# A change to a kernel

A Trainium2 kernel in raw Bass. Each change is traced through the code before it is run; then its result is given, and at the end why.

## The inputs

From the reference program:

~~~python
D_MODEL = 1024
BATCH = 1
SEQ = 256
DEPTH = 2
HEAD_DIM = 64
MIX_WIDTH = D_MODEL
DIFF_WIDTH = MIX_WIDTH // 2
MOBA_WIDTH = MIX_WIDTH - DIFF_WIDTH
DIFF_HEADS = DIFF_WIDTH // (2 * HEAD_DIM)
DIFF_V_DIM = 2 * HEAD_DIM
MOBA_HEADS = MOBA_WIDTH // HEAD_DIM
PROJ_WIDTH = 3 * DIFF_WIDTH + 3 * MOBA_WIDTH
N_BIAS_HEADS = DIFF_HEADS + MOBA_HEADS
D_FF = ((8 * D_MODEL // 3 + 127) // 128) * 128
CONV_WIDTH = 3
DIFF_Q_BLOCK = 128
MOBA_BLOCK = 256
MOBA_TOPK = 3
MOBA_Q_CHUNK = 64
REL_BUCKETS = 32
REL_MAX_EXACT = REL_BUCKETS // 2
REL_MAX_DISTANCE = 1024
NORM_EPS = 1e-6
N_HEADS = 8
HEAD_DIM_2 = 128
D_ATTN = N_HEADS * HEAD_DIM_2
Q_BLOCK = 128
FORGET_BIAS = 2.0
D_RNN = D_MODEL
N_RNN_BLOCKS = 16
RNN_BLOCK = D_RNN // N_RNN_BLOCKS
CONV_WIDTH_2 = 4
LRU_C = 8.0
D_FF_2 = 2816
N_IN = 3 * D_ATTN + N_HEADS + 2 * D_RNN + 2 * D_MODEL
_drawn_inputs = setup_inputs
def setup_inputs(seed=0):
    out = dict(first_inputs(seed))
    for name, value in second_inputs(seed + 1).items():
        if name != "x":
            out[name + "_2"] = value
    return out
def setup_inputs(seed=0):
    import zlib
    import numpy as np
    out = dict(_drawn_inputs(seed))
    spreads = {}
    factors = {'ln_attn_g': 3.287,
     'qk_norm_g': 4.87,
     'diff_subln_g': 5.6,
     'ln_ffn_g': 4.079,
     'conv_b': 3.971,
     'ffn1_norm_2': 5.185,
     'mix_norm_2': 4.953,
     'q_norm_2': 8.0,
     'k_norm_2': 8.0,
     'conv_b_2': 3.241,
     'lru_b_a_2': 8.0,
     'lru_b_x_2': 8.0,
     'ffn2_norm_2': 5.849}
    for name, (base, spread) in spreads.items():
        noise = np.random.default_rng([zlib.crc32(name.encode()), seed]).standard_normal(out[name].shape)
        drawn = base * np.exp(spread * noise) if base else spread * noise
        out[name] = __import__('jax').numpy.asarray(drawn.astype(out[name].dtype))
    for name, factor in factors.items():
        out[name] = (out[name] * factor).astype(out[name].dtype)
    return out
~~~

## The kernel

This version passes the check below. Parts that the changes do not touch are left out, as marked.

~~~python
import math
from contextlib import ExitStack
import concourse.bass as bass
from concourse import mybir
F32 = mybir.dt.float32
F32R = mybir.dt.float32r
BF16 = mybir.dt.bfloat16
ALU = mybir.AluOpType
ACT = mybir.ActivationFunctionType
AX_X = mybir.AxisListType.X
P = 128
LAYERS = 2
SEQ = 256
TB = SEQ // P
D = 1024
KT = D // P
# ... lines 17 to 19 left out
CW = 512
STEPS = 6
# ... lines 22 to 27 left out
BIAS_HEADS = 12
HD1 = 64
HD2 = 128
# ... lines 31 to 35 left out
U_FFN, U_WIN, U_WOUT, U_MIX = 33, 12, 4, 40
# ... lines 37 to 45 left out
K_ID, K_TRI, K_ONEU, K_MASK, K_N = 0, 128, 256, 512, 768
# ... lines 47 to 54 left out
        self.eng, self.sem, self.n = eng, sem, 0
    def link(self, ins):
        self.n += 1
        ins.then_inc(self.sem, 1)
        return self.n
    def wait(self, n=None):
        self.eng.wait_ge(self.sem, self.n if n is None else n)
# ... lines 62 to 66 left out
def build_program(nc, a, out):
    with ExitStack() as ctx:
        def sb(name, shape, dt=F32):
            return ctx.enter_context(nc.sbuf_tensor(name, shape, dt))
        def sem(name):
            return ctx.enter_context(nc.semaphore(name))
# ... lines 73 to 77 left out
        y_hi, y_lo = sb("y_hi", [P, KT, SEQ], F32R), sb("y_lo", [P, KT, SEQ], F32R)
# ... lines 79 to 81 left out
        tmp = sb("tmp", [P, 3072])
        t4 = sb("t4", [P, 1024])
# ... lines 84 to 92 left out
        eps = sb("eps", [P, 1])
        neglam = sb("neglam", [P, LAYERS])
        ss = sb("ss", [P, TB])
        std = sb("std", [P, TB])
        rstd = sb("rstd", [P, TB])
        gss = sb("gss", [P, 16])
        gstd = sb("gstd", [P, 16])
        grstd = sb("grstd", [P, 16])
        warm = sb("warm", [1, 4])
# ... lines 102 to 107 stand in the diff
        ident, tri = cst[:, K_ID:K_ID + P], cst[:, K_TRI:K_TRI + P]
        one_u = cst[:, K_ONEU:K_ONEU + 256]
        mask = cst[:, K_MASK:K_MASK + 256]
        bias = big[:, 0:3 * D].rearrange("p (h k) -> p h k", h=BIAS_HEADS)
# ... lines 112 to 122 left out
        def staged(n):
            return stage[:, 1024 * (n % 2):1024 * (n % 2 + 1)].rearrange("p (t c) -> p t c", t=TB)
        sq = t4[:, :].rearrange("p (t c) -> p t c", t=TB)
# ... lines 126 to 129 left out
        xr_t = v_flat.rearrange("p (t s) -> p t s", t=KT)
# ... lines 131 to 137 stand in the diff
        part_sum = stage[:, :].rearrange("p (t c) -> p t c", t=TB)
        sig = big[:, 2 * D:3 * D].rearrange("p (t c) -> p t c", t=TB)
        prow = tmp[:, 0:1024].rearrange("p (n l c) -> p n l c", n=4, l=LAYERS)
# ... lines 141 to 145 left out
        by_key = nc.dram_tensor("by_key", (LAYERS, H2, 384), F32, kind="Internal").ap()
        bank = [ctx.enter_context(nc.psum_tensor(f"bank{i}", [P, 512], F32)) for i in range(8)]
        A, B, C, E = 0, 2, 4, 6
        raw_full = [sem(f"raw_full{s}") for s in range(NS)]
        hi_ready, lo_ready, part_done = sem("hi_ready"), sem("lo_ready"), sem("part_done")
        half_done = sem("half_done")
        x_ready, turned_x, rh_hi, rh_ready = sem("x_ready"), sem("turned_x"), sem("rh_hi"), sem("rh_ready")
        ss_ready, rstd_ready = sem("ss_ready"), sem("rstd_ready")
        silu_ready, prod_ready, turned_g = sem("silu_ready"), sem("prod_ready"), sem("turned_g")
        g_hi_ready, g_ready = sem("g_hi_ready"), sem("g_ready")
# ... lines 156 to 171 stand in the diff
            sem("f_done"), sem("f_staged"), sem("f_turned"), sem("f_abs"), sem("f_exp"), sem("f_ready"), sem("f_summed"), sem("f_copied"),
            sem("decay_ready"))
        st_by_key, ld_decay = sem("st_by_key"), [sem(f"ld_decay{n}") for n in range(3)]
        gate_in, sig_ready, part_ready, merged_ready, turned_m, m_hi, m_ready = (
            sem("gate_in"), sem("sig_ready"), sem("part_ready"), sem("merged_ready"), sem("turned_m"), sem("m_hi"),
            sem("m_ready"))
        side_loaded, gates_loaded, lin_cleared = sem("side_loaded"), sem("gates_loaded"), sem("lin_cleared")
# ... lines 179 to 203 left out
        def pair_at(where, p):
            block, layer = where
            return 8 * layer + p if block == 1 else 8 * LAYERS + 4 * layer + p
# ... lines 207 to 218 left out
            return ((block, layer + 1) if layer + 1 < LAYERS or block == 2 else (2, 0)), 0
# ... lines 220 to 225 stand in the diff
            return bank[x_banks(where, n)[k % 4]][:, SEQ * (k // 4):SEQ * (k // 4) + SEQ]
        def acc(t, c):
            return bank[C + 2 * c + t]
# ... lines 229 to 232 left out
        def _(sp):
            sp.dma_start(ident, a["const_main"][:, K_ID:K_ID + P]).then_inc(ld_ident, 16)
# ... lines 235 to 375 left out
        def _(pe):
            def three(out_, lh, ll, rh, rl, start, stop):
                pe.matmul(out_, lh, rh, start=start, stop=False, skip_group_check=True)
                pe.matmul(out_, lh, rl, start=False, stop=False, skip_group_check=True)
# ... lines 380 to 386 stand in the diff
                    if ready is not None and t == 0:
                        pe.wait_ge(rh_ready, ready + k + 1)
# ... lines 389 to 397 left out
                    mm.then_inc(part_done, 1)
# ... lines 399 to 404 stand in the diff
                    for kk in range(4):
                        mm = tile(1, kk)
# ... lines 407 to 630 left out
            def turn_staged(n, ready, at, banks):
                pe.wait_ge(ready, at)
                src = staged(n)
                for b in range(2):
                    for i in range(2):
                        for t in range(TB):
                            c = (2 * b + i) * P
                            mm = pe.transpose(bank[banks + b][:, i * SEQ + t * P:i * SEQ + (t + 1) * P],
                                              src[:, t, c:c + P], ident)
                    mm.then_inc(turned_q, 1)
            def scores(where, p):
# ... lines 642 to 651 left out
                for m in range(2):
# ... lines 653 to 659 left out
                    pe.matmul(s[:, 0:256], qk[r, qt, 128:256], qk[r, kt, 0:256], start=True, stop=True,
                              skip_group_check=True)
                    mm = pe.matmul(s[:, 256:384], qk[r, qt, 0:128], qk[r, kt, 0:128], start=True, stop=True,
                                   skip_group_check=True)
# ... lines 664 to 681 stand in the diff
                pe.wait_ge(pt_ready, pair_at(where, 3) + 1)
                for t in range(TB):
                    for p in range(4):
                        o = bank[A + t][:, p * P:(p + 1) * P]
                        pr = probs_d[:, p, :]
                        if t == 0:
                            mm = pe.matmul(o, pr[:, 0:128], v[:, 0, p * P:(p + 1) * P], start=(p == 0), stop=True,
                                           skip_group_check=True)
                        else:
                            pe.matmul(o, pr[:, 128:256], v[:, 0, p * P:(p + 1) * P], start=(p == 0), stop=False,
                                      skip_group_check=True)
                            mm = pe.matmul(o, pr[:, 256:384], v[:, 1, p * P:(p + 1) * P], start=False, stop=True,
# ... lines 694 to 700 stand in the diff
                        for t in range(TB):
                            c = (2 * b + i) * P
                            mm = pe.transpose(bank[A + b][:, i * SEQ + t * P:i * SEQ + (t + 1) * P],
                                              src[:, t, c:c + P], ident)
# ... lines 705 to 731 stand in the diff
                            pe.wait_ge(qk_ready, q0 + 2 * (c - 2) + t + 1)
                    u = u0 + (c + 2 * (n // 2) if l == 0 and c < 2 else 2 * c + n // 2)
                    quarter(u, n // 2, n % 2, (A, B)[c % 2], r_hi, r_lo,
                            KT * norm_at(where, 0) if c == 0 else None, stored)
                def out_part(n, i):
# ... lines 737 to 745 stand in the diff
                def warm(n):
# ... lines 747 to 826 left out
                part(5, 1)
# ... lines 828 to 852 stand in the diff
                turn_x(where, 1, 0)
# ... lines 854 to 858 left out
            for l in range(LAYERS):
# ... lines 860 to 900 left out
                def turned(n):
                    if n:
                        pe.wait_ge(qk_ready, 8 * LAYERS + 16 * l + 2 * n)
# ... lines 904 to 910 stand in the diff
# ... lines 911 to 1069 left out
        def _(act):
            own = Chain(act, act_own)
            A_ = nc.scalar.activation
            def hi(u, h):
                n = 2 * u + h
                if u < UNITS:
                    if n == 0:
                        act.wait_ge(ld_first, 16)
                    else:
                        act.wait_ge(raw_full[u % NS], landed(u))
                    if n >= NH:
                        act.wait_ge(part_done, n + 1 - NH)
                    A_(w_hi[:, n % NH, :], raw[:, u % NS, HALF * h:HALF * (h + 1)], ACT.Copy).then_inc(hi_ready, 1)
# ... lines 1083 to 1294 left out
            def group_std(count, hd, at):
# ... lines 1296 to 1326 stand in the diff
            loads = [(dst, src, ld_par[kind]) for kind, dst, src in param_loads(a, prow) if kind < 2]
            act.dma_start(loads[0][0], loads[0][1]).then_inc(ld_gain, 16)
            for dst, src, done in loads[1:]:
                act.dma_start(dst, src).then_inc(done, 16)
# ... lines 1331 to 1333 left out
            for l in range(LAYERS):
# ... lines 1335 to 1345 left out
                def lambda_exps():
                    if l == 0:
                        act.wait_ge(lam_sum, 1)
                        A_(lgs[:, 7, 4:8], lgs[:, 7, 0:4], ACT.Exp).then_inc(lam_exp, 1)
                def rnn_logs():
                    if l == 0:
                        act.wait_ge(lam_in, 1)
# ... lines 1353 to 1382 stand in the diff
                       ).then_inc(dn_hi, 1)
# ... lines 1384 to 1406 left out
                hi(u0 + 2, 1)
# ... lines 1408 to 1427 stand in the diff
                hi(u0 + 6, 1)
                rnn_logs()
# ... lines 1430 to 1440 stand in the diff
                hi(u0 + 8, 1)
                store(2, 1)
# ... lines 1443 to 1451 stand in the diff
                hi(u0 + 10, 1)
# ... lines 1453 to 1459 left out
                hi(u0 + 12, 1)
# ... lines 1461 to 1486 stand in the diff
                hi(u0 + 15, 1)
# ... lines 1488 to 1493 left out
            for l in range(LAYERS):
# ... lines 1495 to 1527 left out
                def stage_chunk(n, t):
                    if n == 0:
                        act.wait_ge(rstd_ready, norm_at(where, 1) + 1)
                    if n >= 2 and t == 0:
                        act.wait_ge(turned_q, q0 + 2 * (n - 2) + 2)
                    chunk_wait(u + 2 * n + 1, h + n, t)
                    A_(staged(n)[:, t, :], bank[(A, B)[n % 2] + t][:, :], ACT.Identity, scale=rstd[:, t:t + 1]
                       ).then_inc(rnn_staged, 1)
                def store(n, b):
# ... lines 1537 to 1545 left out
                    for i in range(2):
                        tile = 4 * (n // 2) + 2 * b + i
                        cb = C2_BREST + (KT if n % 2 else 0) + tile
                        last = A_((gr_t if n % 2 else xr_t)[:, tile, :], bank[E + b][:, i * SEQ:(i + 1) * SEQ],
                                  ACT.Gelu_apprx_tanh if n % 2 else ACT.Identity, bias=par2[:, l, cb:cb + 1])
                    last.then_inc(qk_ready, 1)
                def squares_of(n):
# ... lines 1553 to 1559 stand in the diff
                    act.wait_ge(f_done, l + 1)
                    if l:
                        act.wait_ge(st_by_key, 16 * l)
                    A_(sums_f[:, 0:256], bank[C][0:H2, 0:256], ACT.Copy).then_inc(f_staged, 1)
# ... lines 1564 to 1744 left out
        def _(dve):
            own = Chain(dve, dve_own)
            V = nc.vector
            def lo_part(dst, src, hi):
                return V.tensor_tensor(dst, src, hi.bitcast(F32), ALU.subtract)
            def lo(u, h):
                n = 2 * u + h
                if u < UNITS:
                    dve.wait_ge(hi_ready, n + 1)
                    lo_part(w_lo[:, n % NH, :], raw[:, u % NS, HALF * h:HALF * (h + 1)], w_hi[:, n % NH, :]
                            ).then_inc(lo_ready, 1)
# ... lines 1756 to 1777 left out
            def add(src, c, t, scale):
                for a0, n in (((0, 256), (256, 256)) if c == 0 else ((CW, CW),)):
                    V.scalar_tensor_tensor(out=x[:, t, a0:a0 + n], in0=src[:, a0 - CW * c:a0 - CW * c + n], scalar=scale,
                                           in1=x[:, t, a0:a0 + n], op0=ALU.mult, op1=ALU.add
                                           ).then_inc(x_ready, n // 256)
# ... lines 1783 to 1878 left out
            def ffn_conv(where, n, f, u0, h0):
# ... lines 1880 to 2020 left out
# ... lines 2021 to 2027 stand in the diff
                dve.wait_ge(gstd_ready, at + 1)
                own.link(V.reciprocal(grstd[:, 0:count], gstd[:, 0:count]))
                own.wait()
                src = stage[:, 1024 * (n % 2):1024 * (n % 2 + 1)].rearrange("p (g d) -> p g d", d=hd)
                V.tensor_tensor(src, src, grstd[:, 0:count].unsqueeze(2).broadcast_to([P, count, hd]), ALU.mult
                                ).then_inc(done, 1)
            def logits(where, p):
# ... lines 2035 to 2046 left out
                for m in range(2):
# ... lines 2048 to 2052 left out
                    for c, ps, ad in ((0, slice(0, 256), add_), (1, slice(256, 384), low)):
                        n = 2 * m + c
                        last = V.tensor_tensor_reduce(out=probs[:, e, m, ps], in0=bank[C + m][:, ps], in1=ad,
                                                      scale=-1.0, scalar=3e38, op0=ALU.add, op1=ALU.min,
                                                      accum_out=nmax[:, e, n:n + 1])
                last.then_inc(logits_ready, 1)
            def normalise(where, p):
                dve.wait_ge(exp_ready, pair_at(where, p) + 1)
# ... lines 2061 to 2088 stand in the diff
                last.then_inc(att_out, 1)
# ... lines 2090 to 2113 left out
            V.memset(lin_x, 0.0).then_inc(lin_cleared, 1)
# ... lines 2115 to 2120 stand in the diff
                def copy_gains():
                    if l == 0:
                        dve.wait_ge(gain_turned, 1)
                        src = bank[E + 1][:, 0:2 * P].rearrange("p (l c) -> p l c", l=LAYERS)
                        V.tensor_copy(par1[:, :, 0:KT], src[:, :, 0:KT]).then_inc(gain_ready, 1)
# ... lines 2126 to 2190 left out
                def rnn_rest():
                    if l == 0:
# ... lines 2193 to 2196 left out
                        own.link(V.tensor_scalar(par2[:, :, C2_POS:C2_POS + KT], c5, -1.0, None, ALU.mult))
                        own.wait()
# ... lines 2199 to 2209 stand in the diff
                    V.tensor_scalar(v[:, t, off:off + CW], bank[(A, B)[c % 2] + t][:, :], rstd[:, t:t + 1], None,
                                    ALU.mult).then_inc(v_ready, 1)
                def dn_low(b):
                    dve.wait_ge(dn_hi, 2 * l + b + 1)
                    V.scalar_tensor_tensor(out=y_lo[:, 2 * b:2 * b + 2, :], in0=two(A + b),
                                           scalar=par1[:, l, C1_SUB:C1_SUB + 1],
                                           in1=y_hi[:, 2 * b:2 * b + 2, :].bitcast(F32), op0=ALU.mult,
                                           op1=ALU.subtract).then_inc(dn_out, 1)
                def add_out(c, t):
                    chunk_wait(u0 + U_WIN + 2 + c, h0 + 6 + c, t)
                    add(bank[(A, B)[c] + t], c, t, 1.0)
                def low_first(k):
                    if l == 0:
                        norm_lo(where, 0, k)
                copy_gains()
# ... lines 2225 to 2264 left out
                lo(u0 + 7, 1)
# ... lines 2266 to 2272 stand in the diff
                lo(u0 + 9, 1)
                logits(where, 1)
                sums(3)
# ... lines 2276 to 2287 stand in the diff
                lo(u0 + 12, 0)
# ... lines 2289 to 2313 stand in the diff
                lo(u0 + 16, 0)
# ... lines 2315 to 2373 left out
                def stage_chunk(n, t):
                    if t == 0:
                        dve.wait_ge(turned_q, q0 + 2 * (n - 2) + 2)
                        dve.wait_ge(side_loaded, 80 * l + 80)
                    chunk_wait(u + 2 * n + 1, h + n, t)
                    V.scalar_tensor_tensor(out=staged(n)[:, t, :], in0=bank[(A, B)[n % 2] + t][:, :],
                                           scalar=rstd[:, t:t + 1], in1=bqkv[:, CW * (n - 4):CW * (n - 3)],
                                           op0=ALU.mult, op1=ALU.add).then_inc(staged_ready, 1)
# ... lines 2382 to 2385 left out
                def copy_v(c, t):
                    chunk_wait(u + 17 + 2 * c, h + 8 + c, t)
                    V.scalar_tensor_tensor(out=v[:, t, CW * c:CW * (c + 1)], in0=bank[(A, B)[c] + t][:, :],
                                           scalar=rstd[:, t:t + 1], in1=bqkv[:, 2 * D + CW * c:2 * D + CW * (c + 1)],
                                           op0=ALU.mult, op1=ALU.add).then_inc(v_ready, 1)
# ... lines 2391 to 2658 left out
~~~

## The check

Each version is built for the chip and then run in the instruction-level simulator with its race detector on. The run must end, and the outputs must be finite and agree with the reference within bounds. A version can fail by a data race, a semaphore race, a deadlock, NaN or inf, wrong values, a read of memory that it has not written, or a refusal by the build. The simulator fills memory that was never written with NaN and refuses most reads of bytes that still belong to an earlier tile. The race detector takes semaphore waits and drains, with what follows from them, as order. Queue order serves between TensorE's matmuls and transposes, except in the row-tile case below; on another engine it does not order a compute instruction's write after an earlier compute instruction's read, whatever the distance. It also counts as data races, when nothing orders them, two engines on one PSUM bank and 32-partition quadrant, reads included; two matmuls from different row tiles of one tiling mode into one bank and quadrant; and two Pool instructions in which different Q7 cores both read or both write the same 16 partitions, the cores being counted from each operand's start partition. A wait on an engine's compute instruction covers its earlier compute instructions. Most reads of SBUF or PSUM bytes last written under another tensor's name are refused, padding included.

## Change 1, to the kernel above

~~~diff
--- before.py
+++ after.py
@@ -102,6 +102,9 @@
         nmax = sb("nmax", [P, 2, 4])
         esum = sb("esum", [P, 2, 4])
         esc = sb("esc", [P, 2, 4])
+        hsum = sb("hsum", [P, 8, 4])
+        hrec = sb("hrec", [P, 8, 4])
+        rsq = sb("rsq", [P, TB, 4])
         lgs = sb("lgs", [P, 8, 16])
         lf = sb("lf", [P, TB * H2])
         sums_f = sb("sums_f", [H2, 384])
@@ -131,7 +134,7 @@
         gr_t = qk[:, 8:16, :]
         probs = tmp[:, 0:1536].rearrange("p (e m k) -> p e m k", e=2, m=2)
         probs_d = tmp[:, 1536:3072].rearrange("p (n k) -> p n k", n=4)
-        probs_t = tmp[:, 1536:2304].rearrange("p (m k) -> p m k", m=2)
+        probs_t = [tmp[:, 1536 + 768 * n:2304 + 768 * n].rearrange("p (m k) -> p m k", m=2) for n in range(2)]
         decay = [d.rearrange("p (m k) -> p m k", m=2) for d in (
             big[:, 3 * D:3 * D + 768], big[:, 3 * D + 768:3 * D + 1536], t4[:, 0:768], tmp[:, 2304:3072])]
         decay01 = big[:, 3 * D:3 * D + 1536].rearrange("p (h k) -> p h k", h=4)
@@ -156,16 +159,17 @@
         spread, factors_ready, scaled = sem("spread"), sem("factors_ready"), sem("scaled")
         conv_main, conv_done, csilu_ready, cprod_ready = (
             sem("conv_main"), sem("conv_done"), sem("csilu_ready"), sem("cprod_ready"))
+        log_ready = sem("log_ready")
         staged_ready, sq_ready, gss_ready, gstd_ready, qn_ready, turned_q, qk_ready = (
             sem("staged_ready"), sem("sq_ready"), sem("gss_ready"), sem("gstd_ready"), sem("qn_ready"),
             sem("turned_q"), sem("qk_ready"))
-        v_ready, q_staged, rnn_staged = sem("v_ready"), sem("q_staged"), sem("rnn_staged")
+        v_ready, rnn_staged = sem("v_ready"), sem("rnn_staged")
         scored, logits_ready, exp_ready, probs_ready, turned_p, pt_ready, pv_done = (
             sem("scored"), sem("logits_ready"), sem("exp_ready"), sem("probs_ready"), sem("turned_p"),
             sem("pt_ready"), sem("pv_done"))
-        att_hi, att_out = sem("att_hi"), sem("att_out")
-        pv_diff, ds_ready, dn_ready, turned_d, dn_hi, dn_out = (
-            sem("pv_diff"), sem("ds_ready"), sem("dn_ready"), sem("turned_d"), sem("dn_hi"), sem("dn_out"))
+        att_hi, att_out, ym_ready, turned_y = sem("att_hi"), sem("att_out"), sem("ym_ready"), sem("turned_y")
+        pv_diff, dn_ready, turned_d, dn_hi, dn_out = (
+            sem("pv_diff"), sem("dn_ready"), sem("turned_d"), sem("dn_hi"), sem("dn_out"))
         lru_conv, lru_lin, lru_gates, lru_m, lru_sqrt, lru_y, lru_hi, lru_done = (
             sem(f"lru_{n}") for n in ("conv", "lin", "gates", "m", "sqrt", "y", "hi", "done"))
         f_done, f_staged, f_turned, f_abs, f_exp, f_ready, f_summed, f_copied, decay_ready = (
@@ -220,6 +224,10 @@
         def att_at(where, p):
             block, layer = where
             return 4 * layer + p - 4 if block == 1 else 4 * LAYERS + 4 * layer + p
+        def probs_at(where, p):
+            return 4 * where[1] + p if where[0] == 1 else 4 * LAYERS + 4 * where[1] + p
+        def side(p, t):
+            return bank[(C, E)[p % 2] + t][:, 384:512]
         def x_banks(where, n):
             return (C, C + 1, E, E + 1) if (where[0] == 1 and n == 1) or where == (1, 0) and n == 0 else (B, B + 1, C, C + 1)
         def x_tile(where, n, k):
@@ -380,7 +388,7 @@
                 return pe.matmul(out_, ll, rh, start=False, stop=stop, skip_group_check=True)
             def nothing():
                 pass
-            def quarter(u, half, n, banks, oh, ol, ready=None, free=None):
+            def quarter(u, half, n, banks, oh, ol, ready=None, free=None, each=None):
                 def tile(t, kk):
                     k = 4 * half + kk
                     s, c = (2 * u + kk // 2) % NH, CW * (kk % 2)
@@ -399,6 +407,8 @@
                 elif n == 0:
                     pe.wait_ge(lo_ready, 2 * u + 2)
                     for kk in range(4):
+                        if each is not None:
+                            each(kk)
                         mm = tile(0, kk)
                     mm.then_inc(half_done, 1)
                 else:
@@ -664,18 +674,24 @@
                 mm.then_inc(scored, 1)
             def turn(where, p):
                 no = pair_at(where, p)
-                pe.wait_ge(probs_ready, no + 1)
-                if p:
+                if where[0] == 1 and p >= 4:
+                    pe.wait_ge(exp_ready, no + 1)
+                else:
+                    pe.wait_ge(probs_ready, probs_at(where, p) + 1)
+                if where[0] == 1 and p < 4:
+                    if p >= 2:
+                        pe.wait_ge(pt_ready, no - 1)
+                elif p:
                     pe.wait_ge(pt_ready, no)
-                if (where[0] == 1 and p > 4) or (where[0] == 2 and p):
+                if where[0] == 2 and p:
                     pe.wait_ge(att_out, att_at(where, p - 1) + 1)
                 if where[0] == 2 and p == 0:
                     pe.wait_ge(qk_ready, 8 * LAYERS + 16 * where[1] + 16)
-                maps = 1 if where[0] == 1 and p < 4 else 2
-                for m in range(maps):
+                maps = (E + p % 2,) if where[0] == 1 and p < 4 else (E, E + 1)
+                for m, b in enumerate(maps):
                     e = probs[:, p % 2, m, :]
                     for c, at in ((0, 256), (1, 0), (2, 128)):
-                        mm = pe.transpose(bank[E + m][:, 128 * c:128 * c + 128], e[:, at:at + 128], ident)
+                        mm = pe.transpose(bank[b][:, 128 * c:128 * c + 128], e[:, at:at + 128], ident)
                 mm.then_inc(turned_p, 1)
             def weigh_diff(where):
                 pe.wait_ge(v_ready, 4 * where[1] + 2)
@@ -694,7 +710,7 @@
                                            skip_group_check=True)
                     mm.then_inc(pv_diff, 1)
             def turn_diff(where):
-                pe.wait_ge(dn_ready, where[1] + 1)
+                pe.wait_ge(dn_ready, 2 * where[1] + 2)
                 src = staged(0)
                 for b in range(2):
                     for i in range(2):
@@ -705,27 +721,42 @@
                     mm.then_inc(turned_d, 1)
             def weigh(where, p):
                 pe.wait_ge(pt_ready, pair_at(where, p) + 1)
-                if where[0] == 1:
-                    pe.wait_ge(v_ready, 4 * where[1] + 4)
-                else:
-                    pe.wait_ge(v_ready, 4 * LAYERS + 4 * where[1] + 4)
+                pe.wait_ge(v_ready, 4 * LAYERS + 4 * where[1] + 4)
+                pt = probs_t[0]
                 for m in range(2):
-                    if where[0] == 1:
-                        o, c0, n = bank[E][64 * m:64 * m + 64, :], 512 + (2 * (p - 4) + m) * 64, 64
-                    else:
-                        o, c0, n = bank[E + m][:, :], (2 * p + m) * P, P
-                    pe.matmul(o[:, 0:256], v[:, 0, c0:c0 + n], probs_t[:, m, 0:256], start=True, stop=False,
+                    o, c0 = bank[E + m][:, :], (2 * p + m) * P
+                    pe.matmul(o[:, 0:256], v[:, 0, c0:c0 + P], pt[:, m, 0:256], start=True, stop=False,
                               skip_group_check=True)
-                    mm = pe.matmul(o[:, 128:256], v[:, 1, c0:c0 + n], probs_t[:, m, 256:384], start=False,
+                    mm = pe.matmul(o[:, 128:256], v[:, 1, c0:c0 + P], pt[:, m, 256:384], start=False,
                                    stop=True, skip_group_check=True)
                 mm.then_inc(pv_done, 1)
+            def weigh_heads(where, p):
+                pe.wait_ge(pt_ready, pair_at(where, p) + 1)
+                pe.wait_ge(v_ready, 4 * where[1] + 4)
+                if p >= 6:
+                    pe.wait_ge(att_out, att_at(where, p - 2) + 1)
+                pt = probs_t[p % 2]
+                for m in range(2):
+                    c0 = 512 + (2 * (p - 4) + m) * 64
+                    pe.matmul(side(p, 0)[:, 64 * m:64 * m + 64], pt[:, m, 0:128], v[:, 0, c0:c0 + 64], start=True,
+                              stop=True, skip_group_check=True)
+                    pe.matmul(side(p, 1)[:, 64 * m:64 * m + 64], pt[:, m, 128:256], v[:, 0, c0:c0 + 64], start=True,
+                              stop=False, skip_group_check=True)
+                    mm = pe.matmul(side(p, 1)[:, 64 * m:64 * m + 64], pt[:, m, 256:384], v[:, 1, c0:c0 + 64],
+                                   start=False, stop=True, skip_group_check=True)
+                mm.then_inc(pv_done, 1)
+            def turn_heads(where, p):
+                pe.wait_ge(ym_ready, 2 * att_at(where, p) + 2)
+                for t in range(TB):
+                    mm = pe.transpose(side(p, t), staged(1)[:, t, P * (p - 4):P * (p - 3)], ident)
+                mm.then_inc(turned_y, 1)
             pe.wait_ge(ld_ident, 16)
             for l in range(LAYERS):
                 where = (1, l)
                 u0 = base(where)
                 q0 = 8 * l
                 def turned(i):
-                    turn_staged(i, qn_ready, 4 * l + i + 1, (A, B)[i % 2])
+                    turn_staged(i, qn_ready, 8 * l + 2 * i + 2, (A, B)[i % 2])
                 def part(c, n):
                     def stored(t):
                         if c >= 2:
@@ -737,9 +768,10 @@
                     def y_tiles(t):
                         pe.wait_ge(dn_out, 2 * l + 2)
                         pe.wait_ge(v_ready, 4 * l + 4)
-                    if n == 2 and i == 0:
-                        pe.wait_ge(att_out, att_at(where, 7) + 1)
-                    quarter(u0 + U_WIN + n, n // 2, i, (A, B)[n % 2], y_hi, y_lo, None, y_tiles if n < 2 else None)
+                    def y_tile(kk):
+                        pe.wait_ge(att_out, att_at(where, 4 + kk) + 1)
+                    quarter(u0 + U_WIN + n, n // 2, i, (A, B)[n % 2], y_hi, y_lo, None, y_tiles if n < 2 else None,
+                            y_tile if n == 2 and i == 0 else None)
                 def first(i):
                     c, n = ((0, 0), (0, 1), (1, 0), (1, 1), (0, 2), (0, 3), (1, 2), (1, 3))[i] if l == 0 else (i // 4, i % 4)
                     part(c, n)
@@ -828,25 +860,29 @@
                 turn(where, 2)
                 scores(where, 4)
                 turn(where, 3)
+                weigh_diff(where)
                 part(5, 2)
-                weigh_diff(where)
                 scores(where, 5)
                 turn(where, 4)
                 part(5, 3)
+                turn_diff(where)
                 scores(where, 6)
-                turn_diff(where)
-                weigh(where, 4)
+                turn(where, 5)
+                weigh_heads(where, 4)
+                weigh_heads(where, 5)
                 scores(where, 7)
-                turn(where, 5)
-                weigh(where, 5)
+                turn(where, 6)
+                turn_heads(where, 4)
                 out_part(0, 0)
-                turn(where, 6)
+                turn_heads(where, 5)
+                weigh_heads(where, 6)
                 out_part(0, 1)
-                weigh(where, 6)
+                turn(where, 7)
+                turn_heads(where, 6)
                 out_part(1, 0)
-                turn(where, 7)
+                weigh_heads(where, 7)
                 out_part(1, 1)
-                weigh(where, 7)
+                turn_heads(where, 7)
                 out_part(2, 0)
                 out_part(2, 1)
                 out_part(3, 0)
@@ -904,7 +940,7 @@
                     if n < 4:
                         turn_staged(n, rnn_staged, 8 * l + 2 * n + 2, E)
                     else:
-                        turn_staged(n, qn_ready, 4 * LAYERS + 4 * l + n - 3, E)
+                        turn_staged(n, qn_ready, 8 * LAYERS + 4 * l + n - 3, E)
                 def turn_merged(c):
                     pe.wait_ge(merged_ready, 4 * l + 2 * c + 2)
                     if c == 0:
@@ -1296,31 +1332,44 @@
                 act.wait_ge(gss_ready, at + 1)
                 A_(gstd[:, 0:count], gss[:, 0:count], ACT.Sqrt, bias=eps[:, :], scale=1.0 / hd
                    ).then_inc(gstd_ready, 1)
+            def group_rstd(count, hd, at):
+                act.wait_ge(gss_ready, at + 1)
+                A_(gstd[:, 0:count], gss[:, 0:count], ACT.Ln, bias=eps[:, :], scale=1.0 / hd).then_inc(log_ready, 1)
+                act.wait_ge(log_ready, at + 1)
+                A_(gstd[:, 0:count], gstd[:, 0:count], ACT.Exp, scale=-0.5).then_inc(gstd_ready, 1)
             def exps(where, p):
                 act.wait_ge(logits_ready, pair_at(where, p) + 1)
                 e = p % 2
                 for m in range(2):
                     for c, cs in ((0, slice(0, 256)), (1, slice(256, 384))):
-                        n = 2 * m + c
+                        n, at = 2 * m + c, 2 * (1 - c) + m
+                        total = hsum[:, p, at:at + 1] if where[0] == 1 else esum[:, e, n:n + 1]
                         last = A_(probs[:, e, m, cs], probs[:, e, m, cs], ACT.Exp, bias=nmax[:, e, n:n + 1],
-                                  scale=-1.0, accum_out=esum[:, e, n:n + 1])
+                                  scale=-1.0, accum_out=total)
                 last.then_inc(exp_ready, 1)
             def copy_turned(where, p):
                 no = pair_at(where, p)
                 act.wait_ge(turned_p, no + 1)
                 if where[0] == 1 and p < 4:
-                    last = A_(probs_d[:, p, :], bank[E][:, 0:384], ACT.Copy)
+                    last = A_(probs_d[:, p, :], bank[E + p % 2][:, 0:384], ACT.Copy)
                 else:
-                    if att_at(where, p):
+                    if where[0] == 1 and p < 6:
+                        act.wait_ge(pv_diff, 2 * where[1] + 2)
+                    elif where[0] == 1:
+                        act.wait_ge(pv_done, att_at(where, p) - 1)
+                    else:
                         act.wait_ge(pv_done, att_at(where, p))
+                    pt = probs_t[p % 2 if where[0] == 1 else 0]
                     for m in range(2):
-                        last = A_(probs_t[:, m, :], bank[E + m][:, 0:384], ACT.Copy)
+                        last = A_(pt[:, m, :], bank[E + m][:, 0:384], ACT.Copy)
                 last.then_inc(pt_ready, 1)
             def att_high(where, p):
-                act.wait_ge(pv_done, att_at(where, p) + 1)
                 if where[0] == 1:
-                    last = A_(y_hi[:, p, :], bank[E][:, 0:SEQ], ACT.Copy)
+                    act.wait_ge(turned_y, att_at(where, p) + 1)
+                    for t in range(TB):
+                        last = A_(y_hi[:, p, t * P:(t + 1) * P], side(p, t), ACT.Copy)
                 else:
+                    act.wait_ge(pv_done, att_at(where, p) + 1)
                     for m in range(2):
                         last = A_(y_hi[:, 2 * p + m, :], bank[E + m][:, 0:SEQ], ACT.Copy)
                 last.then_inc(att_hi, 1)
@@ -1353,30 +1402,23 @@
                         own.link(A_(lgs[:, 1, :], lgs[:, 0, :], ACT.Exp))
                         own.wait()
                         A_(lgs[:, 2, :], lgs[:, 1, :], ACT.Ln, bias=1.0).then_inc(lam_log, 1)
-                def stage_chunk(i, t):
+                def squares_of(i, t):
                     if i == 0:
                         act.wait_ge(rstd_ready, norm_at(where, 0) + 1)
-                    if t == 0 and i >= 2:
-                        act.wait_ge(turned_q, q0 + 2 * (i - 2) + 2)
+                    if t == 0 and 5 * l + i:
+                        act.wait_ge(gss_ready, 5 * l + i)
                     chunk_wait(u0 + (2 if (l, i) == (0, 0) else 2 * i + 1), h0 + i, t)
-                    A_(staged(i)[:, t, :], bank[(A, B)[i % 2] + t][:, :], ACT.Identity, scale=rstd[:, t:t + 1]
-                       ).then_inc(q_staged, 1)
-                def squares_of(i):
-                    if 5 * l + i:
-                        act.wait_ge(gss_ready, 5 * l + i)
-                    act.wait_ge(q_staged, 8 * l + 2 * i + 2)
-                    A_(sq, staged(i), ACT.Square).then_inc(sq_ready, 1)
+                    A_(sq[:, t, :], bank[(A, B)[i % 2] + t][:, :], ACT.Square, scale=rstd[:, t:t + 1]
+                       ).then_inc(sq_ready, 1)
                 def deviations(i):
-                    group_std(16, HD1, 5 * l + i)
-                def stage_diff(t):
+                    group_rstd(16, HD1, 5 * l + i)
+                def squares_diff(t):
+                    if t == 0:
+                        act.wait_ge(gss_ready, 5 * l + 4)
                     act.wait_ge(pv_diff, 2 * l + t + 1)
-                    A_(staged(0)[:, t, :], bank[A + t][:, :], ACT.Copy).then_inc(ds_ready, 1)
-                def squares_diff():
-                    act.wait_ge(ds_ready, 2 * l + 2)
-                    act.wait_ge(gss_ready, 5 * l + 4)
-                    A_(sq, staged(0), ACT.Square).then_inc(sq_ready, 1)
+                    A_(sq[:, t, :], bank[A + t][:, :], ACT.Square).then_inc(sq_ready, 1)
                 def deviations_diff():
-                    group_std(8, HD2, 5 * l + 4)
+                    group_rstd(8, HD2, 5 * l + 4)
                 def dn_high(b):
                     act.wait_ge(turned_d, 2 * l + b + 1)
                     A_(y_hi[:, 2 * b:2 * b + 2, :], two(A + b), ACT.Identity, scale=par1[:, l, C1_SUB:C1_SUB + 1]
@@ -1408,20 +1450,19 @@
                 hi(u0 + 3, 0)
                 hi(u0 + 3, 1)
                 deviation_x(where, 0)
+                nc.scalar.preload_act_table_set("natural_log_exp_and_others")
                 hi(u0 + 4, 0)
                 hi(u0 + 4, 1)
-                stage_chunk(0, 0)
-                stage_chunk(0, 1)
-                squares_of(0)
-                stage_chunk(1, 0)
+                squares_of(0, 0)
+                squares_of(0, 1)
                 deviations(0)
                 wf_high()
                 hi(u0 + 5, 0)
                 hi(u0 + 5, 1)
                 store(0, 0)
-                stage_chunk(1, 1)
                 store(0, 1)
-                squares_of(1)
+                squares_of(1, 0)
+                squares_of(1, 1)
                 lambda_exps()
                 deviations(1)
                 hi(u0 + 6, 0)
@@ -1430,11 +1471,10 @@
                 store(1, 0)
                 store(1, 1)
                 hi(u0 + 7, 0)
-                stage_chunk(2, 0)
+                squares_of(2, 0)
                 hi(u0 + 7, 1)
                 hi(u0 + 8, 0)
-                stage_chunk(2, 1)
-                squares_of(2)
+                squares_of(2, 1)
                 deviations(2)
                 exps(where, 0)
                 store(2, 0)
@@ -1443,9 +1483,8 @@
                 hi(u0 + 9, 0)
                 hi(u0 + 9, 1)
                 hi(u0 + 10, 0)
-                stage_chunk(3, 0)
-                stage_chunk(3, 1)
-                squares_of(3)
+                squares_of(3, 0)
+                squares_of(3, 1)
                 copy_turned(where, 0)
                 deviations(3)
                 exps(where, 1)
@@ -1461,26 +1500,25 @@
                 copy_turned(where, 1)
                 copy_turned(where, 2)
                 copy_turned(where, 3)
+                squares_diff(0)
+                squares_diff(1)
                 exps(where, 4)
-                stage_diff(1)
-                stage_diff(0)
-                squares_diff()
+                deviations_diff()
                 copy_turned(where, 4)
-                deviations_diff()
                 exps(where, 5)
                 dn_high(0)
                 dn_high(1)
+                copy_turned(where, 5)
                 att_high(where, 4)
                 exps(where, 6)
-                copy_turned(where, 5)
                 hi(u0 + 13, 0)
                 hi(u0 + 13, 1)
+                copy_turned(where, 6)
+                att_high(where, 5)
                 hi(u0 + 14, 0)
-                att_high(where, 5)
-                copy_turned(where, 6)
                 exps(where, 7)
+                hi(u0 + 14, 1)
                 att_high(where, 6)
-                hi(u0 + 14, 1)
                 copy_turned(where, 7)
                 hi(u0 + 15, 0)
                 att_high(where, 7)
@@ -1553,7 +1591,7 @@
                     at = 5 * LAYERS + 4 * l + n - 4
                     act.wait_ge(staged_ready, 8 * l + 2 * (n - 4) + 2)
                     act.wait_ge(gss_ready, at)
-                    A_(sq, staged(n), ACT.Square).then_inc(sq_ready, 1)
+                    A_(sq, staged(n), ACT.Square).then_inc(sq_ready, 2)
                 def deviations(n):
                     group_std(8, HD2, 5 * LAYERS + 4 * l + n - 4)
                 def forget_copy():
@@ -2021,7 +2059,7 @@
                 lo(u0 + 34, 0)
                 lo(u0 + 34, 1)
             def head_sums(count, hd, at):
-                dve.wait_ge(sq_ready, at + 1)
+                dve.wait_ge(sq_ready, 2 * at + 2)
                 V.tensor_reduce(gss[:, 0:count], t4[:, :].rearrange("p (g d) -> p g d", d=hd), AX_X, ALU.add
                                 ).then_inc(gss_ready, 1)
             def head_scale(n, count, hd, at, done):
@@ -2061,28 +2099,45 @@
                 e = p % 2
                 own.link(V.reciprocal(esc[:, e, :], esum[:, e, :]))
                 own.wait()
-                if where[0] == 1 and p < 4:
-                    l = where[1]
-                    own.link(V.tensor_scalar(esc[:, e, 2:4], esc[:, e, 2:4], neglam[:, l:l + 1], None, ALU.mult))
+                for m in range(2):
                     for c, cs in ((0, slice(0, 256)), (1, slice(256, 384))):
-                        own.link(V.tensor_scalar(probs[:, e, 0, cs], probs[:, e, 0, cs], esc[:, e, c:c + 1], None,
-                                                 ALU.mult))
-                    own.wait()
-                    for c, cs in ((0, slice(0, 256)), (1, slice(256, 384))):
-                        last = V.scalar_tensor_tensor(out=probs[:, e, 0, cs], in0=probs[:, e, 1, cs],
-                                                      scalar=esc[:, e, 2 + c:3 + c], in1=probs[:, e, 0, cs],
-                                                      op0=ALU.mult, op1=ALU.add)
-                else:
-                    for m in range(2):
-                        for c, cs in ((0, slice(0, 256)), (1, slice(256, 384))):
-                            n = 2 * m + c
-                            last = V.tensor_scalar(probs[:, e, m, cs], probs[:, e, m, cs], esc[:, e, n:n + 1], None,
-                                                   ALU.mult)
+                        n = 2 * m + c
+                        last = V.tensor_scalar(probs[:, e, m, cs], probs[:, e, m, cs], esc[:, e, n:n + 1], None,
+                                               ALU.mult)
                 last.then_inc(probs_ready, 1)
+            def combine(where, p):
+                l, e = where[1], p % 2
+                dve.wait_ge(exp_ready, pair_at(where, p) + 1)
+                own.link(V.reciprocal(hrec[:, p, :], hsum[:, p, :]))
+                own.wait()
+                first_, second = (src[:, p, :].rearrange("p (t m) -> p m t", m=2)[:, m, :]
+                                  for m, src in ((0, hsum), (1, hrec)))
+                own.link(V.scalar_tensor_tensor(out=esc[:, e, 0:2], in0=first_, scalar=neglam[:, l:l + 1], in1=second,
+                                                op0=ALU.mult, op1=ALU.mult))
+                own.wait()
+                for t, cs in ((1, slice(0, 256)), (0, slice(256, 384))):
+                    last = V.scalar_tensor_tensor(out=probs[:, e, 0, cs], in0=probs[:, e, 1, cs],
+                                                  scalar=esc[:, e, t:t + 1], in1=probs[:, e, 0, cs],
+                                                  op0=ALU.mult, op1=ALU.add)
+                last.then_inc(probs_ready, 1)
+            def recips(where, p):
+                dve.wait_ge(exp_ready, pair_at(where, p) + 1)
+                own.link(V.reciprocal(hrec[:, p, :], hsum[:, p, :]))
+                own.wait()
+            def scale_heads(where, p):
+                dve.wait_ge(pv_done, att_at(where, p) + 1)
+                if p == 4:
+                    dve.wait_ge(turned_q, 8 * where[1] + 8)
+                for t in range(TB):
+                    V.tensor_tensor(staged(1)[:, t, P * (p - 4):P * (p - 3)].rearrange("p (m d) -> p m d", m=2),
+                                    side(p, t).rearrange("p (m d) -> p m d", m=2),
+                                    hrec[:, p, 2 * t:2 * t + 2].unsqueeze(2).broadcast_to([P, 2, HD1]), ALU.mult
+                                    ).then_inc(ym_ready, 1)
             def att_low(where, p):
                 dve.wait_ge(att_hi, att_at(where, p) + 1)
                 if where[0] == 1:
-                    last = lo_part(y_lo[:, p, :], bank[E][:, 0:SEQ], y_hi[:, p, :])
+                    for t in range(TB):
+                        last = lo_part(y_lo[:, p, t * P:(t + 1) * P], side(p, t), y_hi[:, p, t * P:(t + 1) * P])
                 else:
                     for m in range(2):
                         last = lo_part(y_lo[:, 2 * p + m, :], bank[E + m][:, 0:SEQ], y_hi[:, 2 * p + m, :])
@@ -2115,6 +2170,7 @@
             for l in range(LAYERS):
                 where = (1, l)
                 u0, h0 = base(where), half0(where)
+                q0 = 8 * l
                 def lo_first(u, h):
                     if l == 0:
                         lo(u, h)
@@ -2199,11 +2255,39 @@
                 def sums(i):
                     head_sums(16, HD1, 5 * l + i)
                 def scale(i):
-                    head_scale(i, 16, HD1, 5 * l + i, qn_ready)
+                    dve.wait_ge(gstd_ready, 5 * l + i + 1)
+                    own.link(V.tensor_tensor(grstd[:, :].rearrange("p (t g) -> p t g", t=TB),
+                                             gstd[:, :].rearrange("p (t g) -> p t g", t=TB),
+                                             rstd[:, :].unsqueeze(2).broadcast_to([P, TB, 8]), ALU.mult))
+                    own.wait()
+                    if i >= 2:
+                        dve.wait_ge(turned_q, q0 + 2 * (i - 2) + 2)
+                    for t in range(TB):
+                        V.tensor_tensor(staged(i)[:, t, :].rearrange("p (g d) -> p g d", d=HD1),
+                                        bank[(A, B)[i % 2] + t][:, :].rearrange("p (g d) -> p g d", d=HD1),
+                                        grstd[:, 8 * t:8 * t + 8].unsqueeze(2).broadcast_to([P, 8, HD1]), ALU.mult
+                                        ).then_inc(qn_ready, 1)
+                def diff_recips():
+                    return hrec[:, 0:4, :].rearrange("p h (t m) -> p m t h", m=2)[:, 0, :, :]
+                def square_recips():
+                    own.link(V.tensor_tensor(rsq[:, :, :], diff_recips(), diff_recips(), ALU.mult))
                 def sums_diff():
-                    head_sums(8, HD2, 5 * l + 4)
+                    dve.wait_ge(sq_ready, 2 * (5 * l + 4) + 2)
+                    own.link(V.tensor_reduce(gss[:, 0:8], t4[:, :].rearrange("p (g d) -> p g d", d=HD2), AX_X, ALU.add))
+                    own.wait()
+                    V.tensor_tensor(gss[:, 0:8].rearrange("p (t h) -> p t h", t=TB),
+                                    gss[:, 0:8].rearrange("p (t h) -> p t h", t=TB), rsq[:, :, :], ALU.mult
+                                    ).then_inc(gss_ready, 1)
                 def scale_diff():
-                    head_scale(0, 8, HD2, 5 * l + 4, dn_ready)
+                    dve.wait_ge(gstd_ready, 5 * l + 4 + 1)
+                    own.link(V.tensor_tensor(grstd[:, 0:8].rearrange("p (t h) -> p t h", t=TB),
+                                             gstd[:, 0:8].rearrange("p (t h) -> p t h", t=TB), diff_recips(), ALU.mult))
+                    own.wait()
+                    for t in range(TB):
+                        V.tensor_tensor(staged(0)[:, t, :].rearrange("p (h d) -> p h d", d=HD2),
+                                        bank[A + t][:, :].rearrange("p (h d) -> p h d", d=HD2),
+                                        grstd[:, 4 * t:4 * t + 4].unsqueeze(2).broadcast_to([P, 4, HD2]), ALU.mult
+                                        ).then_inc(dn_ready, 1)
                 def copy_v(c, t):
                     off = CW * (c - 4)
                     chunk_wait(u0 + 2 * c + 1, h0 + c, t)
@@ -2266,7 +2350,7 @@
                 sums(2)
                 logits(where, 0)
                 scale(2)
-                normalise(where, 0)
+                combine(where, 0)
                 lo(u0 + 8, 0)
                 lo(u0 + 8, 1)
                 lo(u0 + 9, 0)
@@ -2276,12 +2360,13 @@
                 lo(u0 + 10, 0)
                 scale(3)
                 logits(where, 2)
-                normalise(where, 1)
+                combine(where, 1)
                 logits(where, 3)
-                normalise(where, 2)
+                combine(where, 2)
                 lo(u0 + 10, 1)
                 lo(u0 + 11, 0)
-                normalise(where, 3)
+                combine(where, 3)
+                square_recips()
                 copy_v(4, 0)
                 copy_v(4, 1)
                 lo(u0 + 11, 1)
@@ -2289,25 +2374,29 @@
                 lo(u0 + 12, 1)
                 logits(where, 4)
                 copy_v(5, 0)
-                normalise(where, 4)
+                recips(where, 4)
+                copy_v(5, 1)
                 logits(where, 5)
                 sums_diff()
                 scale_diff()
-                copy_v(5, 1)
+                recips(where, 5)
                 logits(where, 6)
-                normalise(where, 5)
-                att_low(where, 4)
+                scale_heads(where, 4)
                 dn_low(0)
                 dn_low(1)
-                normalise(where, 6)
+                scale_heads(where, 5)
+                recips(where, 6)
+                logits(where, 7)
+                att_low(where, 4)
                 lo(u0 + 13, 0)
                 lo(u0 + 13, 1)
                 att_low(where, 5)
-                logits(where, 7)
+                scale_heads(where, 6)
+                recips(where, 7)
+                lo(u0 + 14, 0)
                 att_low(where, 6)
-                normalise(where, 7)
-                lo(u0 + 14, 0)
                 lo(u0 + 14, 1)
+                scale_heads(where, 7)
                 lo(u0 + 15, 0)
                 att_low(where, 7)
                 lo(u0 + 15, 1)
~~~

### Trace

**1. The diff, hunk by hunk.**
- SBUF gains `hsum`, `hrec` `[P,8,4]` and `rsq` `[P,TB,4]`, 288 bytes per partition in all.
- `probs_t` becomes a list: `tmp` columns 1536:2304 and 2304:3072.
- Semaphores added: `log_ready`, `ym_ready`, `turned_y`. Removed: `q_staged`, `ds_ready`.
- `probs_at` and `side(p,t)` are new. `side` is bank 4+t for even p and 6+t for odd p, columns 384:512.
- `quarter` takes `each`.
- `turn` waits on `exp_ready` for p >= 4 of block 1, and alternates banks 6 and 7 for p < 4.
- `turn_diff` and `turned` count two increments per item.
- `weigh` is kept for block 2. `weigh_heads` and `turn_heads` serve block 1, and `out_part` waits per head tile.
- The PE, ACT and DVE issue orders for pairs 4 to 7 are rewritten.
- ACT: `group_rstd` by Ln and Exp, `exps` sums into `hsum`, `att_high` waits on `turned_y`, squares are read from PSUM.
- DVE: `combine`, `recips`, `scale_heads`, a new `scale`, `sums_diff` and `scale_diff`.

**2. Counts of the changed semaphores.**
`sq_ready`: block 1 gives 2 per item over 5 items a layer. `head_sums` waits `2*at+2`; at=0 gives 2, at=4 gives 10, and layer 1 starts at 12. Block 2 adds 2 at once, and its first at=10 waits 22, which is 20+2.
`qn_ready`: block 1 gives 8 a layer, and `turned(0)` to `turned(3)` wait 2, 4, 6, 8. Block 2 starts from 8*LAYERS=16 and waits `16+4l+n-3`, so n=4 waits 17, matching single increments.
`dn_ready` reaches 2 per layer and `turn_diff` waits `2l+2`. These agree.

**3. `probs_ready` count.**
In block 1 only `combine` increments it, 4 a layer. `probs_at` gives 4l+p there, and 8+4l+p in block 2. Pairs 4 to 7 use `exp_ready` at `pair_at+1`, so at layer 0 the waits are 5, 6, 7, 8.

**4. `hsum` layout.**
`at = 2*(1-c)+m`: c=0 (queries 128:256) fills slots 2 and 3, and c=1 fills 0 and 1, so the slot is 2t+m. `combine` reads m=0 from `hsum` and m=1 from `hrec`. For t=1 it scales 0:256, and for t=0 it scales 256:384. The factor is neglam * S0 / S1, which leaves S0 times the wanted map. `scale_diff` multiplies by `diff_recips()`, the 1/S0 entries, and `sums_diff` by their squares. The algebra holds.

**5. Are the new operands legal?**
`scale` and `scale_diff` read one PSUM tensor and one SBUF tensor. `scale_heads` does the same. `squares_of` reads PSUM on ScalarE. `weigh_heads` writes 64 fp32 columns inside 384:512 of one bank. No GpSimd operand is in PSUM. No illegal form appears. `preload_act_table_set` has no printed definition, so nothing rests on it.

**6. Can the first head pairs on TensorE advance?**
The new PE order is `scores(5)`, `turn(4)`, `part(5,3)`, `turn_diff`, `scores(6)`, `turn(5)`, `weigh_heads(4)`, `weigh_heads(5)`, `scores(7)`, `turn(6)`, `turn_heads(4)`.
ACT runs `exps(4)`, `deviations_diff`, `copy_turned(4)`, `exps(5)`, `dn_high(0)`, `dn_high(1)`, `copy_turned(5)`, `att_high(4)`, `exps(6)`.
DVE runs `logits(4)`, `copy_v(5,0)`, `recips(4)`, `copy_v(5,1)`, `logits(5)`, `sums_diff`, `scale_diff`, `recips(5)`, `logits(6)`, `scale_heads(4)`.
`deviations_diff` needs `sums_diff`, which follows `logits(5)`, which needs `scores(5)`; that is earlier on PE. `turn_diff` needs `scale_diff`, which needs that deviation. `copy_turned(4)` needs `turn(4)`, and `weigh_heads(4)` needs `copy_turned(4)`. This stretch can advance.

**7. What does `att_high(4)` need on ACT at layer 0?**
Its line is `act.wait_ge(turned_y, att_at(where, p) + 1)`. `att_at((1,0),4)` is 4*0+4-4 = 0, so it needs `turned_y` >= 1. The only increment of that new semaphore is `mm.then_inc(turned_y, 1)` in `turn_heads`, and the first call is `turn_heads(where, 4)`. Its own wait, `ym_ready` >= 2, is met by `scale_heads(4)`.

**8. What stands before `turn_heads(4)` on PE?**
`turn(where, 6)` does. With block 1 and p >= 4 it runs `pe.wait_ge(exp_ready, no + 1)`, where `no` = 6, so it needs `exp_ready` >= 7. Each `exps` call increments once. `exps(0)` to `exps(5)` give 6. The seventh comes from `exps(where, 6)`.

**9. What stands before `exps(6)` on ACT?**
The hunk keeps `att_high(where, 4)` directly before `exps(where, 6)` as context lines. The old `att_high(4)` waited on `pv_done`, met by `weigh(4)` earlier on PE. The new one waits on `turned_y`. The cycle is therefore:
- ACT is held at `att_high(4)` until `turn_heads(4)`.
- PE is held at `turn(6)`, ahead of `turn_heads(4)`, until `exps(6)`.
- `exps(6)` is behind `att_high(4)` on ACT.

Could another increment break it? `exp_ready` is incremented in `exps` alone, on ACT, in program order. `turned_y` did not exist before, so no unprinted unchanged line can raise it. `scores(7)` comes before `turn(6)` and, even if it passes, supplies neither semaphore. The cycle holds on every schedule.

**10. Bank sharing around the same place.**
`weigh_heads(4)` writes banks 4 and 5, columns 384:512. `logits(6)` reads `bank[C + m][:, ps]` in those banks. PE reaches `weigh_heads(4)` after `turn(5)` with waits `exp_ready` 6, `pt_ready` 5 and `v_ready` 4, all produced without `logits(6)`. No printed line orders the two. The Trainium skill's PSUM page states that TensorE and VectorE on one bank and quadrant collide even at disjoint columns. `scores(7)` beside `scale_heads(4)` has the same shape, though the waits of `scores` are left out. This is a second fault, an unordered pair rather than an unavoidable stop.

**11. The later pairs.**
ACT has `copy_turned(6)`, `att_high(5)`, then `exps(7)`; PE has `turn_heads(5)` before `turn(7)`. That pair has no such cycle, so the order error is confined to pair 4 against pair 6.

**12. Weighing.**
The counts, sums layout and operands close. Two faults remain: the bank conflict of step 10, which a detector might name before the stop, and the circular wait of steps 7 to 9, which no timing avoids and which prevents the first layer from finishing. Ranking the certain fault first, the forecast is that the run would hang at `turn(6)` against `att_high(4)`, with a data race as the main alternative.

Verdict before the run: it deadlocks (chance of passing: 2 in 100).

### Result

The version failed with a data race.

~~~text
PsumBankConflict: PSUM bank conflict (core 0): DVE READ(bank4) and the earlier PE WRITE(bank4) both use PSUM bank 4, partitions 0-31, and nothing orders them: the earlier instruction is PE instruction #433 and engine DVE is only synchronized with PE instructions through #423.
Prior Instruction I-1307 :  PE Matmult out=[dt.float32@bank4_set+448:[[512, 128], [1, 64]]] in=[dt.float32@v_set+576:[[2048, 128], [1, 64]], dt.float32@tmp_set+1920:[[3072, 128], [1, 128]]] start_tensor_calc=True stop_tensor_calc=True tile_size=(128, 128) tile_position=(0, 0) 
Current Instruction I-15320 : DVE TENSOR_TENSOR_REDUCE_ADD_MIN wait:S[turned_p]>=5 out=[dt.float32@tmp_set:[[3072, 128], [1, 256]], dt.float32@nmax_set:[[8, 128], [1, 1]]] in=[dt.float32@bank4_set:[[512, 128], [1, 256]], dt.float32@big_set+2303:[[5120, 128], [-1, 256]], 300000000000000000000000000000000000000, -1] isa_opcode=174 verify=True op_name=TENSOR_TENSOR_REDUCE_ADD_MIN rd1_en=True subdim=0 shape=CustomDveShape.TTSS imm2=0.0 row=1 perf_max=0 stateful=False 
~~~

## Trying a fix

Step 10 found it: PE #433, `weigh_heads(4)`, writes bank 4 at 448 unordered with `logits(6)`, the DVE read behind `turned_p` >= 5. All `side` banks need isolation from scores and turns; finishing `logits(7)` first frees banks 4 and 5. Steps 7 to 9's circular wait goes too.

~~~diff
--- before.py
+++ after.py
@@ -228,5 +228,5 @@
             return 4 * where[1] + p if where[0] == 1 else 4 * LAYERS + 4 * where[1] + p
         def side(p, t):
-            return bank[(C, E)[p % 2] + t][:, 384:512]
+            return bank[C + p % 2][:, 128 * t:128 * t + 128]
         def x_banks(where, n):
             return (C, C + 1, E, E + 1) if (where[0] == 1 and n == 1) or where == (1, 0) and n == 0 else (B, B + 1, C, C + 1)
@@ -732,4 +732,5 @@
                 mm.then_inc(pv_done, 1)
             def weigh_heads(where, p):
+                pe.wait_ge(logits_ready, pair_at(where, 7) + 1)
                 pe.wait_ge(pt_ready, pair_at(where, p) + 1)
                 pe.wait_ge(v_ready, 4 * where[1] + 4)
@@ -869,7 +870,7 @@
                 scores(where, 6)
                 turn(where, 5)
+                scores(where, 7)
                 weigh_heads(where, 4)
                 weigh_heads(where, 5)
-                scores(where, 7)
                 turn(where, 6)
                 turn_heads(where, 4)
@@ -1510,6 +1511,6 @@
                 dn_high(1)
                 copy_turned(where, 5)
+                exps(where, 6)
                 att_high(where, 4)
-                exps(where, 6)
                 hi(u0 + 13, 0)
                 hi(u0 + 13, 1)
@@ -2382,4 +2383,5 @@
                 recips(where, 5)
                 logits(where, 6)
+                logits(where, 7)
                 scale_heads(where, 4)
                 dn_low(0)
@@ -2387,5 +2389,4 @@
                 scale_heads(where, 5)
                 recips(where, 6)
-                logits(where, 7)
                 att_low(where, 4)
                 lo(u0 + 13, 0)
~~~

The wait for `logits_ready` 8 ends score traffic before either `side` bank is written. Each parity then owns one bank, and `pv_done`, `ym_ready`, `turned_y`, `att_hi` and `att_out` order its users; `turn` keeps banks 6 and 7. `exps(6)` no longer waits for `turn_heads(4)`. The risks are a left-out wait in `scores` or `logits`, the weight-slot count behind `hi`, and a hidden fault in a later stretch. A pass is likelier than not. Chance of passing: 76 in 100.

The patched version passed the check.

The pass bears out the order from `logits(7)` to the first head write and the exchange of `exps(6)` with `att_high(4)`; no run tested any hunk alone, and the patched version was not run on a chip. It cures the fault. It gives up the spare columns 384:512 in four banks, and the first weighing now comes after `scores(7)` and `logits(7)` instead of before them. No bank is left over for the heads alone: banks 0 to 3 serve `turn_diff`, `part` and `out_part`, banks 4 and 5 the scores, and banks 6 and 7 the turns.

## Why change 1 failed

The deciding rule is bank and quadrant, not column: it stands in the check and on the Trainium skill's PSUM page. Before the change `weigh` wrote `bank[E]`, away from the `bank[C + m]` that `logits` reads. A chip would be harmed where the two overlap in time: the PSUM page gives an error status and wrong reads even at disjoint columns.

The trace in hindsight. Step 10 found the exact pair and rightly called it unordered. The false step is step 12, which ranked the hang first as the fault "which no timing avoids", as if the report of the race depended on timing. The detector tests order by waits and drains, with what follows from them, so a conflicting pair on two engines that nothing of this kind orders is reported once both are reached. Step 12 also counts too few faults with "Two faults remain": `turn(6)` writes banks 6 and 7, and `scale_heads(5)` reads `side(5, t)` in the same banks with no wait between them. That pair was not run to; the patch moves the odd heads out of banks 6 and 7.

The printed queues also show which fault is met first. PE issues `scores(6)` and `weigh_heads(4)` before it reaches `turn(6)`, and DVE reaches `logits(6)` before `scale_heads(4)`. Each member stands in its own queue ahead of anything that the cycle holds, so both run although the cycle exists.

The cycle of steps 7 to 9 follows from the printed lines but was not run to. The patched version lacks it: `exps(where, 6)` comes before `att_high(where, 4)`. The second bank pair of step 10, `scores(7)` beside `scale_heads(4)`, was not run to either; the patched version puts `scores(7)` ahead of `weigh_heads(4)`.

To carry over. When spare columns of a PSUM bank are given to a new result, list every access that still reads or writes that bank and quadrant, and demand an order by waits, direct or through other waits, for each pair on two different engines. If a hang is also found, check whether both members of an unordered pair issue before the blocked wait; if so the race is reported first.
